# A change to a kernel

A Trainium2 kernel in Tile for eight cores. Each change is traced through the code before it is run; then its result is given, and at the end why.

## The inputs

From the reference program:

~~~python
D_MODEL = 1024
BATCH = 1
SEQ = 1024
DEPTH = 2
GRID_W = 64
ATTN_Q_HEADS = 8
ATTN_KV_HEADS = 2
ATTN_HEAD_DIM = 64
ATTN_WIDTH = ATTN_Q_HEADS * ATTN_HEAD_DIM
ATTN_KV_WIDTH = ATTN_KV_HEADS * ATTN_HEAD_DIM
Q_BLOCK = 128
RET_HEADS = 4
RET_HEAD_DIM = 128
RET_WIDTH = RET_HEADS * RET_HEAD_DIM
RET_CHUNK = 128
N_BRANCHES = 2
ROPE_THETA = 10000.0
EPS = 1e-6
IN_SPLITS = (ATTN_WIDTH, ATTN_KV_WIDTH, ATTN_KV_WIDTH, ATTN_WIDTH,
             RET_WIDTH, RET_WIDTH, RET_WIDTH, RET_WIDTH, N_BRANCHES * D_MODEL)
D_IN = sum(IN_SPLITS)
kernel_name = "hybrid_gqa_retention_gated_encoder"
_drawn_inputs = setup_float32
def setup_float32(seed: int = 0) -> dict:
    key = jax.random.key(0)
    ks = jax.random.split(key, 14)
    f32 = jnp.float32
    x = jax.random.normal(ks[0], (BATCH, SEQ, D_MODEL), f32)
    norm_g = 1.0 + 0.02 * jax.random.normal(ks[1], (DEPTH, D_MODEL), f32)
    w_in = jax.random.normal(ks[2], (DEPTH, D_MODEL, D_IN), f32) * D_MODEL ** -0.5
    attn_q_norm = 1.0 + 0.02 * jax.random.normal(ks[3], (DEPTH, ATTN_HEAD_DIM), f32)
    attn_k_norm = 1.0 + 0.02 * jax.random.normal(ks[4], (DEPTH, ATTN_HEAD_DIM), f32)
    base_logit = jnp.log(2.0 ** (5.0 + jnp.arange(RET_HEADS, dtype=f32)) - 1.0)
    ret_decay_fwd = base_logit[None] + 0.1 * jax.random.normal(ks[5], (DEPTH, RET_HEADS), f32)
    ret_decay_bwd = base_logit[None] + 0.1 * jax.random.normal(ks[6], (DEPTH, RET_HEADS), f32)
    ret_gn_w = 1.0 + 0.02 * jax.random.normal(ks[7], (DEPTH, RET_WIDTH), f32)
    w_branch_attn = jax.random.normal(ks[8], (DEPTH, ATTN_WIDTH, D_MODEL), f32) * ATTN_WIDTH ** -0.5
    w_branch_ret = jax.random.normal(ks[9], (DEPTH, RET_WIDTH, D_MODEL), f32) * RET_WIDTH ** -0.5
    w_out = jax.random.normal(ks[10], (DEPTH, D_MODEL, D_MODEL), f32) * D_MODEL ** -0.5
    final_norm_g = 1.0 + 0.02 * jax.random.normal(ks[11], (D_MODEL,), f32)
    return {"x": x, "norm_g": norm_g, "w_in": w_in, "attn_q_norm": attn_q_norm,
            "attn_k_norm": attn_k_norm, "ret_decay_fwd": ret_decay_fwd,
            "ret_decay_bwd": ret_decay_bwd, "ret_gn_w": ret_gn_w,
            "w_branch_attn": w_branch_attn, "w_branch_ret": w_branch_ret,
            "w_out": w_out, "final_norm_g": final_norm_g}
def setup_float32(seed=0):
    import zlib
    import numpy as np
    out = dict(_drawn_inputs(seed))
    spreads = {}
    factors = {'norm_g': 2.789,
     'attn_q_norm': 8.0,
     'attn_k_norm': 8.0,
     'ret_gn_w': 6.353,
     'final_norm_g': 2.831}
    for name, (base, spread) in spreads.items():
        noise = np.random.default_rng([zlib.crc32(name.encode()), seed]).standard_normal(out[name].shape)
        drawn = base * np.exp(spread * noise) if base else spread * noise
        out[name] = __import__('jax').numpy.asarray(drawn.astype(out[name].dtype))
    for name, factor in factors.items():
        out[name] = (out[name] * factor).astype(out[name].dtype)
    return out
def setup_inputs():
    return {k: jnp.asarray(v).astype(jnp.bfloat16) for k, v in setup_float32(0).items()}
~~~

## The kernel

This version passes the check below. Parts that the changes do not touch are left out, as marked.

~~~python
import numpy as np
from concourse import mybir, bass
from concourse.masks import make_identity
from concourse.libnrt import PhysicalAddress, get_dma_mask_from_physical, logical_to_physical_core_id
F32 = mybir.dt.float32
F16 = mybir.dt.float16
BF16 = mybir.dt.bfloat16
ALU = mybir.AluOpType
ACT = mybir.ActivationFunctionType
AX = mybir.AxisListType
P = 128
NR = 8
EPS = 1e-6
GROUP = [list(range(NR))]
QA, KA, VA, GA, QR, KR, VR, GR, GM = 0, 512, 640, 768, 1280, 1792, 2304, 2816, 3328
OFF_K, OFF_V, OFF_KR, OFF_VR, PAY = 0, 256, 388, 900, 1412
def input_shard_spec():
    return {"x": (None, ("core_a", "core_b"), None)}
def rope_tables():
# ... lines 20 to 22 left out
    for hd in (64, 128):
# ... lines 24 to 27 left out
        parts.append(np.stack([c, c], axis=2).reshape(1024, hd))
        parts.append(np.stack([-sn, sn], axis=2).reshape(1024, hd))
    return np.concatenate(parts, axis=1).astype(np.float16)
def kernel(tc, ins, outs):
    nc = tc.nc
    V, S, G, T = nc.vector, nc.scalar, nc.gpsimd, nc.tensor
    pid = nc.sync.partition_id()
    par = pid % 2
    rope_d = nc.inline_tensor(rope_tables(), name="rope_tab")
    rank_d = nc.inline_tensor((np.arange(NR, dtype=np.float32) * P).reshape(NR, 1), name="rank_tab")
    w_in, w_ba, w_br, w_o = ins["w_in"], ins["w_branch_attn"], ins["w_branch_ret"], ins["w_out"]
    dma_log = []
    def after(d, ins_):
# ... lines 41 to 50 stand in the diff
        return d
    with (
        tc.sbuf_pool(name="const", bufs=1) as cp,
        tc.sbuf_pool(name="wts", bufs=8) as wp,
        tc.sbuf_pool(name="work", bufs=1) as sp,
        tc.sbuf_pool(name="tmp", bufs=2) as tp,
        tc.psum_pool(name="psa", bufs=2) as pa,
        tc.psum_pool(name="psb", bufs=1) as pb,
        tc.psum_pool(name="psf", bufs=2) as pf,
        tc.psum_pool(name="pso", bufs=1) as po_,
        tc.manual_schedule(engines={mybir.EngineType.PE, mybir.EngineType.DVE, mybir.EngineType.Activation,
                                    mybir.EngineType.SP}),
    ):
        def t1k(shape, name):
            return tp.tile(shape, F16, name=name, tag="t1k", bufs=15)
        def t2k(shape, dt, name):
            return tp.tile(shape, dt, name=name, tag="t2k", bufs=3)
        rope = cp.tile([P, 2, 384], F16, name="rope")
        rk = cp.tile([P, 1], F32, name="rk")
        gn_rows = cp.tile([16, P], BF16, name="gn_rows")
        qkw = cp.tile([P, 2, 2, 64], BF16, name="qkw")
        dec = cp.tile([P, 2, 8], BF16, name="dec")
# ... lines 73 to 110 stand in the diff
            for nm, src in (("wba", w_ba[l]), ("wbr", w_br[l])):
                t = wp.tile([P, 2, 4, 512], BF16, name="wt", tag="w")
                v = src.rearrange("(k p) c -> p k c", p=P)
                for j, c in ((0, par * 512), (1, (1 - par) * 512)):
                    dd = ld(t[:, j], v[:, :, bass.ds(c, 512)])
                    if first:
                        after(dd, gate)
                    first = False
                d[nm] = t
            for j, c in ((0, par * 512), (1, (1 - par) * 512)):
                t = wp.tile([P, 4, 1024], BF16, name="wt", tag="w")
                for k2 in range(2):
# ... lines 123 to 128 stand in the diff
        ident = cp.tile([P, P], F16, name="ident")
        identb = cp.tile([16, 16], BF16, name="identb")
        mhalf = cp.tile([P, 8], F32, name="mhalf")
        kscale = cp.tile([P, 1], F32, name="kscale")
        wz = cp.tile([P, 512], F16, name="wz")
        V.memset(wz[:], 0.0)
        V.memset(mhalf[:], -0.5)
        V.memset(kscale[:], float(np.log(P ** -0.5)))
        iot = sp.tile([P, 8, P], F32, name="iot", tag="AT", bufs=2)
        G.iota(iot[:], pattern=[[-P, 8], [1, P]], base=0, channel_multiplier=-1, allow_small_or_imprecise_dtypes=True)
        make_identity(nc, ident32[:])
        pay = [cp.tile([P, PAY], F16, name=f"pay{l}") for l in range(2)]
        every = cp.tile([P, NR, PAY], F16, name="every")
        qT = cp.tile([65, 8, P], F16, name="qT")
        qrT = cp.tile([P, 4, P], F16, name="qrT")
        ug = cp.tile([P, 2, 512], F16, name="ug")
        tgR = cp.tile([P, 2, 512], F16, name="tgR")
        hTr = cp.tile([P, 8, P], F16, name="hTr")
        nmz = cp.tile([P, 8, 65], F16, name="nmz")
        G.memset(nmz[:], 0.0)
        for l in range(2):
            G.memset(pay[l][:, OFF_K:OFF_K + 256], 0.0)
            G.memset(pay[l][64:65, OFF_K:OFF_K + 256], 1.0)
            G.memset(pay[l][:, OFF_V:OFF_V + 132], 2.0)
        def keep_warm(n):
# ... lines 154 to 159 stand in the diff
        gT = cp.tile([P, 16], F32, name="gT")
        dpos = cp.tile([P, 8, P], F16, name="dpos")
        dneg = cp.tile([P, 8, P], F16, name="dneg")
        dm = cp.tile([P, 2, 4, 2, 2, P], F16, name="dm")
        atab = cp.tile([P, 2, 2, 2, 2, 64], F16, name="atab")
        x = cp.tile([P, 1024], F32, name="x")
        x16 = cp.tile([P, 1024], F16, name="x16")
        ssx = cp.tile([P, 2, 2], F32, name="ssx")
        def make_atab(l, t):
            sc = 0.125 if t == 0 else 1.0
            w_ = qkw[:, t, l, :]
            wv = w_.rearrange("p (a f j) -> p a f j", a=2, f=2)
            for m in range(2):
                V.scalar_tensor_tensor(atab[:, l, t, m, 0, :], rope[:, m, 0:64], sc, w_, ALU.mult, ALU.mult)
                sv = rope[:, m, 64:128].rearrange("p (a f j) -> p a f j", a=2, f=2)
# ... lines 175 to 180 stand in the diff
            eb = tp.tile([P, 8, P], F16, name="eb", bufs=2)
            S.activation(ef[:], dpos[:], ACT.Exp, scale=lg[:, i:i + 1], bias=kscale[:, 0:1])
            S.activation(eb[:], dneg[:], ACT.Exp, scale=nlg[:, 8 + i:9 + i], bias=kscale[:, 0:1])
            return h, ef, eb
        def mask_min(hm):
            h, ef, eb = hm
            s, hh = h // 2, h % 2
            for m in range(2):
                b = m ^ s
                V.tensor_tensor(dm[:, s, :, m, hh, :], ef[:, b::2, :], eb[:, b::2, :], ALU.min)
        def rstd_ms(ss, n, inv):
            ms = tp.tile([P, 8], F32, name="ms", bufs=4)
            r = tp.tile([P, 8], F32, name="rs", bufs=4)
            V.tensor_scalar(ms[:, 0:n], ss, inv, EPS, ALU.mult, ALU.add)
            with tc.high_priority():
                G.tensor_tensor(r[:, 0:n], ms[:, 0:n], mhalf[:, 0:n], ALU.pow)
            return r
        def rope_rot(dst, t, tabc, tabs, nh, hd):
            a = t1k([P, 512], "ra")
            b = t1k([P, 512], "rb")
# ... lines 201 to 204 left out
            V.tensor_tensor(av, tv, tabc.unsqueeze(1).to_broadcast([P, nh, hd]), ALU.mult)
# ... lines 206 to 208 left out
            for f in range(2):
                V.tensor_tensor(
                    b5[:, :, :, f, :], t5[:, :, :, 1 - f, :],
                    s4[:, :, f, :].unsqueeze(1).to_broadcast([P, nh, 2, q]), ALU.mult)
            V.tensor_tensor(dst, a[:, 0:n], b[:, 0:n], ALU.add)
        def sumsq(src, ss_col, eng):
            junk = t2k([P, 1024], F16, "junk")
            n = src.shape[-1]
            if eng == "act":
                S.activation(junk[:, 0:n], src, ACT.Square, accum_out=ss_col)
            else:
                V.tensor_tensor_reduce(junk[:, 0:n], src, src, 1.0, 0.0, ALU.mult, ALU.add, ss_col)
        def norm_pe(src, r):
            dg = tp.tile([P, P], F16, name="dg")
            V.tensor_scalar(dg[:], ident[:], r[:, 0:1], None, ALU.mult)
            pt = pa.tile([P, 8, P], F32, name="psa")
            for k in range(8):
# ... lines 226 to 236 stand in the diff
                r = lg_ % 8
                pd = logical_to_physical_core_id(lg_ - r + (r ^ 1), arm.node_id_4, trn_type="TRN2")
                yield r % 2, arm.pa, PhysicalAddress.from_phys(pd)
        def fused_pair(cc, sem, moves):
            for p_, me, peer in each_arm():
                ts = []
                for k, (dst, src0, src1) in enumerate(moves):
                    n = 8 // len(moves)
                    m0 = ((1 << n) - 1) << (k * n)
                    ts.append(bass.RemoteDMATransfer(
                        dma_engine_mask=m0, src=src0, dst=bass.Dst(dst(p_), rid=me.rid, pnc=me.pnc, write_sem=sem.sem)))
                    ts.append(bass.RemoteDMATransfer(
                        dma_engine_mask=m0 << 8, src=src1, dst=bass.Dst(dst(p_), rid=peer.rid, pnc=peer.pnc, write_sem=sem.sem)))
                cc.remote_dma_fused(ts)
        def to_peer(cc, sem, dst, src):
            for p_, me, peer in each_arm():
                cc.remote_dma(dst, src, remote_sem=sem, pid=peer.pnc, routing_id=peer.rid, dma_engine_mask=0xffff)
        dflat = dec[:].rearrange("p a b -> p (a b)")
        V.tensor_scalar(l1[:], dflat, -1.0, None, ALU.mult)
# ... lines 256 to 267 stand in the diff
            with tc.collective(replica_groups=GROUP, shared_outs=shared, sems=6) as cc:
                hTo = sp.tile([P, 8, P], F16, name="hTo")
                hTp = hTr
                if l == 0:
                    hTp = sp.tile([P, 8, P], F16, name="hTp", tag="goT")
                    ss0 = tp.tile([P, 8], F32, name="ss", bufs=4)
# ... lines 274 to 286 stand in the diff
                    make_atab(0, 1)
                    make_atab(0, 0)
                    V.tensor_scalar(dneg[:], iot[:], rk[:, 0:1], 0.0, ALU.add, ALU.min)
# ... lines 290 to 298 stand in the diff
                    to_peer(cc, cc.sems[4], hTr[:], hTo[:])
                    cc.wait_inc(cc.sems[4], 16, acquire=[hTr[:]])
                hTs = (hTo, hTp)
                def zmm(nm, m, c0, n, ps, ks=range(8)):
                    for k in ks:
                        T.matmul(ps, lhsT=hTs[m][:, k, :], rhs=w[nm][:, k, c0:c0 + n], start=(k == 0), stop=(k == 7))
                py = pay[l]
                qsT = sp.tile([64, 2, 4, P], F16, name="qsT")
                qsR = sp.tile([P, 2, 2, P], F16, name="qsR")
                ugs = sp.tile([P, 2, 512], F16, name="ugs", tag="mT")
                qro, qrr, kr_ = [None] * 2, [None] * 2, [None] * 2
                def sq_red(z, nh):
                    n = nh * 64
                    sq = t2k([P, 512], F32, "sq")
                    S.activation(sq[:, 0:n].rearrange("p (h d) -> p h d", h=nh), z, ACT.Square)
                    ss = tp.tile([P, 8], F32, name="ss", bufs=4)
                    return sq, ss
                def red_ms(sq, ss, nh):
                    V.tensor_reduce(ss[:, 0:nh], sq[:, 0:nh * 64].rearrange("p (h d) -> p h d", h=nh), AX.X, ALU.add)
                    return rstd_ms(ss[:, 0:nh], nh, 1.0 / 64)
                def q_copy(m, ps):
                    zq = t1k([P, 512], "zk")
                    S.copy(zq[:], ps[:, 0])
                    return zq
                def q_rope(m, zq):
                    qn = t1k([P, 256], "qn")
                    qrr[m] = t1k([P, 256], "krr")
                    rope_rot(qn[:], zq[:, 256:512], atab[:, l, 0, m, 0, :], atab[:, l, 0, m, 1, :], 4, 64)
                    rope_rot(qrr[m][:], zq[:, 0:256], rope[:, m, 128:256], rope[:, m, 256:384], 2, P)
                    return qn
                def q_scale(m, qn, rs):
                    qro[m] = t1k([P, 256], "qro")
                    V.tensor_tensor(
                        qro[m][:].rearrange("p (h d) -> p h d", h=4), qn[:].rearrange("p (h d) -> p h d", h=4),
                        rs[:, 0:4].unsqueeze(2).to_broadcast([P, 4, 64]), ALU.mult)
                def q_T(m):
                    pt = pb.tile([P, 6, P], F16, name="psb")
                    for h in range(4):
                        T.transpose(pt[0:64, 2 + h, :], qro[m][:, h * 64:(h + 1) * 64], ident[:])
                    for h in range(2):
                        T.transpose(pt[:, h, :], qrr[m][:, h * P:(h + 1) * P], ident[:])
                    V.tensor_copy(out=qsT[:, m], in_=pt[0:64, 2:6, :])
                    S.copy(qsR[:, m], pt[:, 0:2, :])
                def kr_copy(m, ps):
                    zr = t1k([P, 256], "zr")
                    S.copy(zr[:], ps[:, 0, 0:256])
                    S.copy(py[:, OFF_VR + m * 256:OFF_VR + (m + 1) * 256], ps[:, 0, 256:512])
                    kr_[m] = t1k([P, 256], "krr")
# ... lines 347 to 349 left out
                def kr_T():
                    pt = pb.tile([P, 2, 2, P], F16, name="psb")
                    for m in range(2):
                        for h in range(2):
                            T.transpose(pt[:, m, h, :], kr_[m][:, h * P:(h + 1) * P], ident[:])
                    return S.copy(py[:, OFF_KR:OFF_KR + 512].rearrange("p (m g q) -> p m g q", m=2, g=2), pt[:])
                def gg_out(m, ps):
                    th = t2k([P, 512], F32, "th")
                    S.activation(th[:], ps[:], ACT.Tanh, scale=0.5)
                    V.scalar_tensor_tensor(ugs[:, m], th[:], 1.0, ps[:], ALU.add, ALU.mult)
                def qslot():
                    return pa.tile([P, 2, 512], F32, name="psa")
                kps = pf.tile([P, 512], F32, name="psf")
                zk = t1k([P, 2, 128], "zk")
                def k_sq():
                    S.copy(zk[:], kps[:, 0:256].rearrange("p (m c) -> p m c", m=2))
                    r_ = sq_red(zk[:, :, 0:64], 2)
                    G.tensor_copy(out=py[:, OFF_V:OFF_V + 132].rearrange("p (m c) -> p m c", m=2)[:, :, 0:64], in_=zk[:, :, 64:128])
                    return r_
                def k_rope():
                    kn = t1k([P, 2, 64], "kn")
                    for m in range(2):
                        rope_rot(kn[:, m], zk[:, m, 0:64], atab[:, l, 1, m, 0, :], atab[:, l, 1, m, 1, :], 1, 64)
                    return kn
                zmm("kv", 0, 0, 128, kps[:, 0:128])
                if l == 0:
                    zmm("kv", 1, 0, 128, kps[:, 128:256])
                    sk = k_sq()
                    rsk = red_ms(*sk, 2)
                    kn = k_rope()
                q0 = qslot()
                zmm("q", 0, 0, 512, q0[:, 0])
                zq0 = q_copy(0, q0)
                sq0 = sq_red(zq0[:, 256:512].rearrange("p (h d) -> p h d", h=4), 4)
                if l == 1:
# ... lines 385 to 393 stand in the diff
                    rq0 = red_ms(*sq0, 4)
                    qn0 = q_rope(0, zq0)
                q1 = qslot()
                zmm("q", 1, 0, 512, q1[:, 0], range(0, 4) if l == 0 else range(8))
                def k_send():
# ... lines 399 to 405 stand in the diff
                if l == 0:
                    inca = k_send()
                    zmm("q", 1, 0, 512, q1[:, 0], range(4, 8))
# ... lines 409 to 414 stand in the diff
                    inca = k_send()
                rq1 = red_ms(*sq1, 4)
                q_T(0)
                qn1 = q_rope(1, zq1)
                zmm("kr", 0, 0, 512, r0_[:, 0], range(4, 8))
                zr0 = kr_copy(0, r0_)
                q_scale(1, qn1, rq1)
                r1_ = qslot()
                zmm("kr", 1, 0, 512, r1_[:, 0], range(0, 5))
                q_T(1)
                kr_rope(0, zr0)
                zmm("kr", 1, 0, 512, r1_[:, 0], range(5, 8))
                with tc.high_priority():
                    fused_pair(cc, cc.sems[1], [
# ... lines 429 to 439 stand in the diff
                cc.wait_inc(cc.sems[0], inca, acquire=[every[:, :, 0:OFF_KR]])
                cc.wait_inc(cc.sems[1], 16, acquire=[qT[:], qrT[:]])
                cc.wait_inc(cc.sems[5], incb, acquire=[every[:, :, OFF_KR:PAY]])
                load_late(l, w, gate)
                if l == 0:
                    wl = load_layer(1)
                ev = every
                goT = sp.tile([P, 8, P], F16, name="goT", tag="goT")
                goa = sp.tile([P, 512], F16, name="goa")
                tgL = sp.tile([P, 2, 512], F16, name="tgL", tag="tgL")
                tgs = sp.tile([P, 2, 512], F16, name="tgs", tag="tgs")
                def qk1(g, h):
                    ps = pa.tile([P, 2, 512], F32, name="psa")
                    for j in range(2):
                        T.matmul(ps[:, j], lhsT=qT[0:64, g * 4 + h, :],
                                 rhs=ev[0:64, g + 4 * j:g + 4 * j + 3:2, OFF_K:OFF_K + 256], start=True, stop=True)
                    V.tensor_reduce(nmz[:, g * 4 + h, 64:65], ps[:], AX.XY, ALU.max, negate=True)
                def nm_T(g):
                    pt = pb.tile([P, 4, P], F16, name="psb")
                    for h in range(4):
                        T.transpose(pt[0:65, h, :], nmz[:, g * 4 + h, :], ident[:])
                    V.tensor_copy(out=qT[64:65, g * 4:g * 4 + 4, :], in_=pt[64:65])
                PT = [None, None]
                def qk2(g, bs):
                    if PT[g] is None:
                        PT[g] = sp.tile([P, 4, 2, 4, P], F16, name="PT", tag="PT", bufs=2)
                    for b in bs:
                        j, m = b // 2, b % 2
                        ps = pf.tile([P, 512], F32, name="psf")
                        o = OFF_K + m * P
                        T.matmul(ps[:], lhsT=ev[0:65, 2 * j + g, o:o + P],
                                 rhs=qT[0:65, g * 4:g * 4 + 4, :], start=True, stop=True)
                        S.activation(PT[g][:, j, m].rearrange("p h q -> p (h q)"), ps[:], ACT.Exp)
                def av(g):
                    poa = po_.tile([P, 4, 65], F32, name="pso")
                    for h in range(4):
                        for j in range(4):
                            for m in range(2):
                                o = OFF_V + m * 66
                                T.matmul(poa[:, h, :], lhsT=PT[g][:, j, m, h, :], rhs=ev[:, 2 * j + g, o:o + 65],
                                         start=(j == 0 and m == 0), stop=(j == 3 and m == 1))
                    return poa
                def av_out(g, poa):
                    rec = tp.tile([P, 4, 1], F32, name="rec")
                    V.reciprocal(rec[:], poa[:, :, 64:65])
                    oa = t1k([P, 4, 64], "oa")
                    V.tensor_tensor(oa[:], poa[:, :, 0:64], rec[:].to_broadcast([P, 4, 64]), ALU.mult)
                    V.tensor_tensor(goa[:, g * 256:(g + 1) * 256], oa[:].rearrange("p h d -> p (h d)"),
                                    ug[:, g, 0:256], ALU.mult)
                def goa_T(g):
                    pt = pb.tile([P, 2, P], F16, name="psb")
                    for k in range(2):
                        T.transpose(pt[:, k, :], goa[:, g * 256 + k * P:g * 256 + (k + 1) * P], ident[:])
                    S.copy(goT[:, g * 2:g * 2 + 2, :], pt[:])
                ATs = [None, None]
                def ret_s(s, jj):
                    if ATs[s] is None:
                        ATs[s] = sp.tile([P, 4, 2, 2, P], F16, name="AT", tag="AT", bufs=2)
                    pr = pa.tile([P, 2, 2, 2, P], F32, name="psa")
                    for j2 in range(2):
                        j = jj * 2 + j2
                        for m in range(2):
                            for hh in range(2):
                                o = OFF_KR + (m * 2 + hh) * P
                                T.matmul(pr[:, j2, m, hh, :], lhsT=ev[:, 2 * j + s, o:o + P], rhs=qrT[:, s * 2 + hh, :],
                                         start=True, stop=True)
                    return pr
                def ret_m(s, jj, pr):
                    V.tensor_tensor(ATs[s][:, jj * 2:jj * 2 + 2], pr[:], dm[:, s, jj * 2:jj * 2 + 2], ALU.mult)
                def ret_av(s, por):
                    for hh in range(2):
                        for j in range(4):
                            for m in range(2):
                                o = OFF_VR + m * 256 + hh * P
                                T.matmul(por[:, s * 2 + hh, :], lhsT=ATs[s][:, j, m, hh, :], rhs=ev[:, 2 * j + s, o:o + P],
                                         start=(j == 0 and m == 0), stop=(j == 3 and m == 1))
                def gm_out(m, b, ps):
                    S.activation((tgL, tgs)[m][:, b], ps[:], ACT.Tanh, scale=0.5)
                qk1(0, 0)
                qk1(0, 1)
# ... lines 520 to 526 stand in the diff
                gg_out(1, g1_)
                fused_pair(cc, cc.sems[2], [(lambda p_: ug[:, p_, :], ugs[:, 0], ugs[:, 1])])
                cc.wait_inc(cc.sems[2], 16, acquire=[ug[:]])
                qk1(0, 3)
                mk.append(mask_exp(l, 2))
                mask_min(mk[1])
# ... lines 533 to 538 stand in the diff
                zmm("gm1", 1, 0, 512, ps[:], range(0, 2))
                qk2(0, (0, 1))
                qk1(1, 1)
                zmm("gm1", 1, 0, 512, ps[:], range(2, 4))
                qk2(0, (2, 3))
                qk1(1, 2)
                zmm("gm1", 1, 0, 512, ps[:], range(4, 6))
                qk2(0, (4, 5))
                qk1(1, 3)
                zmm("gm1", 1, 0, 512, ps[:], range(6, 8))
                qk2(0, (6, 7))
# ... lines 550 to 556 stand in the diff
                ret_m(0, 0, pr00)
                qk2(1, (0, 1))
                poa0 = av(0)
                pr01 = ret_s(0, 1)
                av_out(0, poa0)
                ret_m(0, 1, pr01)
                qk2(1, (2, 3))
                pr10 = ret_s(1, 0)
                mask_min(mk[3])
                ret_m(1, 0, pr10)
                qk2(1, (4, 5))
                goa_T(0)
                por = po_.tile([P, 4, P], F32, name="pso")
                ret_av(0, por)
# ... lines 571 to 587 stand in the diff
                    V.bn_stats(bst[:, h, :], orr[:, h, :])
# ... lines 589 to 671 stand in the diff
~~~

## The check

Each version is built for the chip and then run in the instruction-level simulator with its race detector on. The run must end, and the outputs must be finite and agree with the reference within bounds. A version can fail by a data race, a semaphore race, a deadlock, NaN or inf, wrong values, a read of memory that it has not written, or a refusal by the build. The simulator fills memory that was never written with NaN and refuses most reads of bytes that still belong to an earlier tile. Tile gives a tile its slot at its first write; tiles of one tag take their slots in the order in which the code first writes them, while other ready work may be reordered; a deadlock over slots is found when the kernel is built.

## Change 1, to the kernel above

~~~diff
--- before.py
+++ after.py
@@ -41,10 +41,10 @@
         tc.add_manual_dep(d.ins, ins_.ins.name,
                           mybir.DependencyInfo(mybir.DependencyClass.Sync, mybir.DependencyReason.DATA),
                           reason="load after exchange")
-    def ld(out, in_):
+    def ld(out, in_, depth=2):
         d = nc.sync.dma_start(out=out, in_=in_)
-        if len(dma_log) >= 2:
-            tc.add_manual_dep(d.ins, dma_log[-2].ins.name,
+        if len(dma_log) >= depth:
+            tc.add_manual_dep(d.ins, dma_log[-depth].ins.name,
                               mybir.DependencyInfo(mybir.DependencyClass.Sync, mybir.DependencyReason.DATA),
                               reason="bounded loads in flight")
         dma_log.append(d)
@@ -73,38 +73,36 @@
         gnw = cp.tile([P, 2, 512], BF16, name="gnw")
         fng = cp.tile([P, 1024], BF16, name="fng")
         xb = [sp.tile([P, 1024], BF16, name=f"xb{m}", tag=("tgL", "tgs")[m]) for m in range(2)]
-        nc.sync.dma_start(out=rk[:], in_=rank_d[bass.ds(pid, 1), :].to_broadcast([P, 1]))
         nc.sync.dma_start(out=xb[0][:], in_=ins["x"][0, bass.ds(par * P, P), :])
         nc.sync.dma_start(out=xb[1][:], in_=ins["x"][0, bass.ds((1 - par) * P, P), :])
         nc.scalar.dma_start(out=dec[:, 0, :], in_=ins["ret_decay_fwd"].rearrange("l h -> (l h)").partition_broadcast(P))
         nc.scalar.dma_start(out=dec[:, 1, :], in_=ins["ret_decay_bwd"].rearrange("l h -> (l h)").partition_broadcast(P))
+        nc.sync.dma_start(out=rk[:], in_=rank_d[bass.ds(pid, 1), :].to_broadcast([P, 1]))
         nc.scalar.dma_start(out=gn_rows[:], in_=ins["norm_g"].rearrange("l (k p) -> (l k) p", p=P))
-        def wload(src, cols, tag="w"):
+        def wload(src, cols, tag="w", depth=2):
             width = sum(n for _, n in cols)
             t = wp.tile([P, 8, width], BF16, name="wt", tag=tag, bufs=2 if tag == "wkv" else 8)
             v = src.rearrange("(k p) c -> p k c", p=P)
             o = 0
             for c, n in cols:
-                ld(t[:, :, o:o + n], v[:, :, bass.ds(c, n)])
+                ld(t[:, :, o:o + n], v[:, :, bass.ds(c, n)], depth)
                 o += n
             return t
         def load_layer(l):
             d = {}
             wi = w_in[l]
             d["kv"] = wload(wi, [(KA + par * 64, 64), (VA + par * 64, 64)], "wkv")
+            d["q"] = wload(wi, [(QR + par * 256, 256), (QA + par * 256, 256)])
             if l == 0:
                 nc.sync.dma_start(out=qkw[:, 0], in_=ins["attn_q_norm"].rearrange("l d -> (l d)").partition_broadcast(P))
                 nc.sync.dma_start(out=qkw[:, 1], in_=ins["attn_k_norm"].rearrange("l d -> (l d)").partition_broadcast(P))
                 nc.sync.dma_start(out=rope[:, 0], in_=rope_d[bass.ds(pid * P, P), :])
                 nc.sync.dma_start(out=rope[:, 1], in_=rope_d[bass.ds((pid // 2) * 256 + (1 - par) * P, P), :])
-            d["q"] = wload(wi, [(QR + par * 256, 256), (QA + par * 256, 256)])
             d["kr"] = wload(wi, [(KR + par * 256, 256), (VR + par * 256, 256)])
             d["gg"] = wload(wi, [(GA + par * 256, 256), (GR + par * 256, 256)])
-            if l == 0:
-                nc.sync.dma_start(out=gnw[:], in_=ins["ret_gn_w"].rearrange("l d -> (l d)").partition_broadcast(P))
             for b in range(2):
                 c0 = GM + b * 1024 + par * 512
-                d[f"gm{b}"] = wload(wi, [(c0, 256), (c0 + 256, 256)])
+                d[f"gm{b}"] = wload(wi, [(c0, 256), (c0 + 256, 256)], depth=2 - (l == 0))
             return d
         def load_late(l, d, gate):
             first = True
@@ -123,6 +121,7 @@
                     ld(t[:, k2 * 2:k2 * 2 + 2], w_o[l][bass.ds(c + k2 * 256, 256), :].rearrange("(k p) c -> p k c", p=P))
                 d[f"wo{j}"] = t
             if l == 0:
+                nc.sync.dma_start(out=gnw[:], in_=ins["ret_gn_w"].rearrange("l d -> (l d)").partition_broadcast(P))
                 nc.sync.dma_start(out=fng[:], in_=ins["final_norm_g"][:].partition_broadcast(P))
         wl = load_layer(0)
         ident32 = cp.tile([P, P], F32, name="ident32")
@@ -154,6 +153,7 @@
             ps = po_.tile([P, 512], F32, name="pso")
             for _ in range(n):
                 T.matmul(ps[:], lhsT=wz[:, 0:P], rhs=wz[:], start=True, stop=True)
+        junk1 = cp.tile([P, 1], F32, name="junk1")
         lg = cp.tile([P, 16], F32, name="lg")
         l1 = cp.tile([P, 16], F32, name="l1")
         nlg = cp.tile([P, 16], F32, name="nlg")
@@ -175,6 +175,12 @@
                 ov = atab[:, l, t, m, 1, :].rearrange("p (a f j) -> p a f j", a=2, f=2)
                 for f in range(2):
                     V.scalar_tensor_tensor(ov[:, :, f, :], sv[:, :, f, :], sc, wv[:, :, 1 - f, :], ALU.mult, ALU.mult)
+        def rstd_x(l):
+            ms = tp.tile([P, 8], F32, name="ms", bufs=4)
+            r = tp.tile([P, 8], F32, name="rs", bufs=4)
+            V.scalar_tensor_tensor(ms[:, 0:1], ssx[:, l, 1:2], 1.0 / 1024, ssx[:, l, 0:1], ALU.mult, ALU.add)
+            G.tensor_tensor(r[:, 0:1], ms[:, 0:1], mhalf[:, 0:1], ALU.pow)
+            return r
         def mask_exp(l, h):
             i = l * 4 + h
             ef = tp.tile([P, 8, P], F16, name="ef", bufs=2)
@@ -226,11 +232,9 @@
                 T.matmul(pt[:, k, :], lhsT=src[:, k * P:(k + 1) * P], rhs=dg[:], start=True, stop=True)
             return pt
         def norm_out(pt, l, dst):
-            for a, b in ((0, 2), (2, 5)):
+            for a, b in ((0, 2), (2, 5), (5, 8)):
                 V.tensor_tensor(dst[:, a:b], pt[:, a:b],
                                 gT[:, l * 8 + a:l * 8 + b].unsqueeze(2).to_broadcast([P, b - a, P]), ALU.mult)
-            for k in range(5, 8):
-                S.activation(dst[:, k], pt[:, k], ACT.Copy, scale=gT[:, l * 8 + k:l * 8 + k + 1])
         def each_arm():
             for arm in tc.SwitchCoreId([mybir.EngineType.Pool], n=256):
                 lg_ = arm.logical
@@ -256,12 +260,13 @@
         V.tensor_tensor(l1[:], l1[:], dflat, ALU.min)
         S.activation(l1[:], l1[:], ACT.Exp)
         S.activation(l1[:], l1[:], ACT.Ln, bias=1.0)
+        S.activation(junk1[:], kscale[:], ACT.Exp)
         V.tensor_copy(out=ident[:], in_=ident32[:])
         V.tensor_copy(out=identb[:], in_=ident32[0:16, 0:16])
         V.tensor_scalar(dpos[:], iot[:], rk[:, 0:1], 0.0, ALU.add, ALU.max)
         gps = pb.tile([P, 16], BF16, name="psb")
+        keep_warm(14)
         T.transpose(gps[:], gn_rows[:], identb[:])
-        keep_warm(14)
         for l in range(2):
             w = wl
             shared = [every[:], qT[:], qrT[:], ug[:], tgR[:], hTr[:]]
@@ -274,13 +279,13 @@
                     ss1 = tp.tile([P, 8], F32, name="ss", bufs=4)
                     sumsq(xb[0][:], ss0[:, 0:1], "dve")
                     r0 = rstd_ms(ss0[:, 0:1], 1, 1.0 / 1024)
-                    sumsq(xb[1][:], ss1[:, 0:1], "act")
+                    sumsq(xb[1][:], ss1[:, 0:1], "dve")
                     V.tensor_scalar(lg[:], dflat, 0.0, None, ALU.min)
                     V.tensor_tensor(lg[:], lg[:], l1[:], ALU.subtract)
                     V.tensor_scalar(nlg[:], lg[:], -1.0, None, ALU.mult)
                     V.tensor_copy(out=gT[:], in_=gps[:])
+                    r1 = rstd_ms(ss1[:, 0:1], 1, 1.0 / 1024)
                     pt0 = norm_pe(xb[0], r0)
-                    r1 = rstd_ms(ss1[:, 0:1], 1, 1.0 / 1024)
                     norm_out(pt0, l, hTo)
                     pt1 = norm_pe(xb[1], r1)
                     norm_out(pt1, l, hTp)
@@ -290,9 +295,7 @@
                     G.tensor_copy(out=x[:], in_=xb[0][:])
                 else:
                     keep_warm(10)
-                    ss = tp.tile([P, 8], F32, name="ss", bufs=4)
-                    V.tensor_tensor(ss[:, 0:1], ssx[:, 0, 0:1], ssx[:, 0, 1:2], ALU.add)
-                    r = rstd_ms(ss[:, 0:1], 1, 1.0 / 1024)
+                    r = rstd_x(0)
                     pt = norm_pe(x16, r)
                     keep_warm(4)
                     norm_out(pt, l, hTo)
@@ -385,9 +388,9 @@
                     zmm("kv", 1, 0, 128, kps[:, 128:256])
                     sk = k_sq()
                     rq0 = red_ms(*sq0, 4)
-                    qn0 = q_rope(0, zq0)
                     rsk = red_ms(*sk, 2)
                     kn = k_rope()
+                    qn0 = q_rope(0, zq0)
                 kro = t1k([P, 2, 64], "kro")
                 V.tensor_tensor(kro[:], kn[:], rsk[:, 0:2].unsqueeze(2).to_broadcast([P, 2, 64]), ALU.mult)
                 if l == 0:
@@ -399,7 +402,7 @@
                     pt = pb.tile([P, 4, P], F16, name="psb")
                     for m in range(2):
                         T.transpose(pt[0:64, m, :], kro[:, m], ident[:])
-                    V.tensor_copy(out=py[0:64, OFF_K:OFF_K + 256].rearrange("p (m c) -> p m c", m=2), in_=pt[0:64, 0:2, :])
+                    S.copy(py[0:64, OFF_K:OFF_K + 256].rearrange("p (m c) -> p m c", m=2), pt[0:64, 0:2, :])
                     with tc.high_priority():
                         return cc.remote_dma_broadcast_einops(every[:, :, 0:OFF_KR], py[:, 0:OFF_KR], remote_sem=cc.sems[0],
                                                               repeat="R p f -> S p R f")
@@ -409,6 +412,7 @@
                 q_scale(0, qn0, rq0)
                 zq1 = q_copy(1, q1)
                 sq1 = sq_red(zq1[:, 256:512].rearrange("p (h d) -> p h d", h=4), 4)
+                mk = [mask_exp(l, 0)]
                 r0_ = qslot()
                 zmm("kr", 0, 0, 512, r0_[:, 0], range(0, 4))
                 if l == 1:
@@ -429,11 +433,11 @@
                         (lambda p_: qT[0:64, p_ * 4:p_ * 4 + 4, :], qsT[:, 0], qsT[:, 1]),
                         (lambda p_: qrT[:, p_ * 2:p_ * 2 + 2, :], qsR[:, 0], qsR[:, 1])])
                 zr1 = kr_copy(1, r1_)
-                mk = [mask_exp(l, 0)]
                 kr_rope(1, zr1)
                 g0_ = pf.tile([P, 512], F32, name="psf")
                 zmm("gg", 0, 0, 512, g0_[:])
                 gate = kr_T()
+                mk.append(mask_exp(l, 1))
                 with tc.high_priority():
                     incb = cc.remote_dma_broadcast_einops(every[:, :, OFF_KR:PAY], py[:, OFF_KR:PAY], remote_sem=cc.sems[5],
                                                           repeat="R p f -> S p R f")
@@ -520,7 +524,6 @@
                 gg_out(0, g0_)
                 g1_ = pf.tile([P, 512], F32, name="psf")
                 zmm("gg", 1, 0, 512, g1_[:], range(0, 4))
-                mk.append(mask_exp(l, 1))
                 qk1(0, 2)
                 zmm("gg", 1, 0, 512, g1_[:], range(4, 8))
                 mask_min(mk[0])
@@ -533,6 +536,7 @@
                 ps = po_.tile([P, 512], F32, name="pso")
                 zmm("gm0", 1, 0, 512, ps[:])
                 gm_out(1, 0, ps)
+                mk.append(mask_exp(l, 3))
                 nm_T(0)
                 qk1(1, 0)
                 ps = po_.tile([P, 512], F32, name="pso")
@@ -550,7 +554,6 @@
                 gm_out(1, 1, ps)
                 to_peer(cc, cc.sems[3], tgR[:], tgs[:])
                 cc.wait_inc(cc.sems[3], 16, acquire=[tgR[:]])
-                mk.append(mask_exp(l, 3))
                 mask_min(mk[2])
                 pr00 = ret_s(0, 0)
                 nm_T(1)
@@ -571,17 +574,19 @@
                 pr11 = ret_s(1, 1)
                 ret_m(1, 1, pr11)
                 qk2(1, (6, 7))
-                ps = pf.tile([P, 512], F32, name="psf")
-                zmm("gm0", 0, 0, 512, ps[:])
-                gm_out(0, 0, ps)
+                ugw = sp.tile([P, 4, P], F16, name="ugw")
+                if l == 0:
+                    V.tensor_scalar(gnw[:], gnw[:], 0.5, None, ALU.mult)
+                G.tensor_tensor(ugw[:].rearrange("p (s h) c -> p s (h c)", s=2), ug[:, :, 256:512],
+                                gnw[:, l, :].rearrange("p (s c) -> p s c", s=2), ALU.mult)
+                gmp = pf.tile([P, 512], F32, name="psf")
+                zmm("gm0", 0, 0, 512, gmp[:], range(0, 3))
                 ret_av(1, por)
+                zmm("gm0", 0, 0, 512, gmp[:], range(3, 8))
                 orr = t2k([P, 4, P], F32, "orr")
                 S.copy(orr[:], por[:])
-                ugw = sp.tile([P, 2, 256], F16, name="ugw")
-                if l == 0:
-                    V.tensor_scalar(gnw[:], gnw[:], 0.5, None, ALU.mult)
-                G.tensor_tensor(ugw[:], ug[:, :, 256:512], gnw[:, l, :].rearrange("p (s c) -> p s c", s=2), ALU.mult)
-                gor = sp.tile([P, 512], F16, name="gor")
+                gm_out(0, 0, gmp)
+                gor = sp.tile([P, 4, P], F16, name="gor")
                 bst = tp.tile([P, 4, 6], F32, name="bst")
                 mv = tp.tile([P, 4, 2], F32, name="mv")
                 for h in range(4):
@@ -589,83 +594,95 @@
                 for h in range(4):
                     V.bn_aggr(mv[:, h, :], bst[:, h, :])
                 rr = rstd_ms(mv[:, :, 1], 4, 1.0)
-                ps = pf.tile([P, 512], F32, name="psf")
-                zmm("gm1", 0, 0, 512, ps[:], range(0, 4))
+                yr = t2k([P, 4, P], F32, "yr")
+                for h in range(4):
+                    V.scalar_tensor_tensor(yr[:, h, :], orr[:, h, :], mv[:, h, 0:1], ugw[:, h, :], ALU.subtract, ALU.mult)
                 poa1 = av(1)
-                zmm("gm1", 0, 0, 512, ps[:], range(4, 8))
-                gm_out(0, 1, ps)
                 av_out(1, poa1)
                 goa_T(1)
-                yr = t1k([P, 512], "yr")
-                for h in range(4):
-                    V.tensor_scalar(yr[:, h * P:(h + 1) * P], orr[:, h, :], mv[:, h, 0:1], rr[:, h:h + 1], ALU.subtract, ALU.mult)
-                V.tensor_tensor(gor[:], yr[:], ugw[:].rearrange("p s c -> p (s c)"), ALU.mult)
-                if l == 0:
-                    make_atab(1, 1)
-                    make_atab(1, 0)
-                pss = [pa.tile([P, 2, 512], F32, name="psa") for c in range(2)]
+                V.tensor_tensor(gor[:], yr[:], rr[:, 0:4].unsqueeze(2).to_broadcast([P, 4, P]), ALU.mult)
+                pa_t = [pf.tile([P, 512], F32, name="psf") for c in range(2)]
+                pr_t = [pa.tile([P, 512], F32, name="psa") for c in range(2)]
                 def branch(nm, c):
                     i = 0 if nm == "wba" else 1
                     for k in range(4):
-                        T.matmul(pss[c][:, i], lhsT=goT[:, 4 * i + k, :], rhs=w[nm][:, c, k, :], start=(k == 0), stop=(k == 3))
+                        T.matmul((pa_t, pr_t)[i][c][:], lhsT=goT[:, 4 * i + k, :], rhs=w[nm][:, c, k, :],
+                                 start=(k == 0), stop=(k == 3))
+                gmq = po_.tile([P, 512], F32, name="pso")
+                zmm("gm1", 0, 0, 512, gmq[:], range(0, 2))
+                branch("wba", 1)
                 branch("wba", 0)
-                branch("wba", 1)
+                tg = (tgL, tgR)
+                m0 = [t1k([P, 512], "m0") for c in range(2)]
+                m1 = [t1k([P, 512], "m1") for c in range(2)]
+                mm = [t1k([P, 512], "mm") for c in range(2)]
                 pt = pb.tile([P, 4, P], F16, name="psb")
                 for k in range(4):
-                    T.transpose(pt[:, k, :], gor[:, k * P:(k + 1) * P], ident[:])
+                    T.transpose(pt[:, k, :], gor[:, k, :], ident[:])
                 S.copy(goT[:, 4:8, :], pt[:])
+                for c in (1, 0):
+                    V.scalar_tensor_tensor(m0[c][:], tg[c][:, 0], 1.0, pa_t[c][:], ALU.add, ALU.mult)
+                zmm("gm1", 0, 0, 512, gmq[:], range(2, 6))
+                branch("wbr", 1)
                 branch("wbr", 0)
-                branch("wbr", 1)
+                zmm("gm1", 0, 0, 512, gmq[:], range(6, 8))
+                gm_out(0, 1, gmq)
                 mT = sp.tile([P, 8, P], F16, name="mT", tag="mT")
                 po = [pf.tile([P, 512], F32, name="psf") for c in range(2)]
-                tg = (tgL, tgR)
-                m0 = [t1k([P, 512], "m0") for c in range(2)]
-                for c in range(2):
-                    V.scalar_tensor_tensor(m0[c][:], tg[c][:, 0], 1.0, pss[c][:, 0], ALU.add, ALU.mult)
-                for c in range(2):
-                    m1 = t1k([P, 512], "m1")
-                    mm = t1k([P, 512], "mm")
-                    V.scalar_tensor_tensor(m1[:], tg[c][:, 1], 1.0, pss[c][:, 1], ALU.add, ALU.mult)
-                    V.tensor_tensor(mm[:], m0[c][:], m1[:], ALU.add)
+                for c in (1, 0):
+                    V.scalar_tensor_tensor(m1[c][:], tg[c][:, 1], 1.0, pr_t[c][:], ALU.add, ALU.mult)
+                    V.tensor_tensor(mm[c][:], m0[c][:], m1[c][:], ALU.add)
                     pt = pb.tile([P, 4, P], F16, name="psb")
                     for k in range(4):
-                        T.transpose(pt[:, k, :], mm[:, k * P:(k + 1) * P], ident[:])
+                        T.transpose(pt[:, k, :], mm[c][:, k * P:(k + 1) * P], ident[:])
                     S.copy(mT[:, c * 4:c * 4 + 4, :], pt[:])
                     for o in range(2):
                         cs = slice(o * 512, o * 512 + 512)
                         for k in range(4):
                             T.matmul(po[o][:], lhsT=mT[:, c * 4 + k, :], rhs=w[f"wo{c}"][:, k, cs],
-                                     start=(c == 0 and k == 0), stop=(c == 1 and k == 3))
+                                     start=(c == 1 and k == 0), stop=(c == 0 and k == 3))
+                if l == 0:
+                    make_atab(1, 1)
+                    make_atab(1, 0)
                 for c in range(2):
                     cs = slice(c * 512, c * 512 + 512)
                     V.scalar_tensor_tensor(x[:, cs], po[c][:], 0.5, x[:, cs], ALU.mult, ALU.add)
                     sumsq(x[:, cs], ssx[:, l, c:c + 1], "act")
-                    if l == 0:
+                V.tensor_scalar(ssx[:, l, 0:1], ssx[:, l, 0:1], 1.0 / 1024, EPS, ALU.mult, ALU.add)
+                if l == 0:
+                    for c in range(2):
+                        cs = slice(c * 512, c * 512 + 512)
                         V.tensor_copy(out=x16[:, cs], in_=x[:, cs])
         ysend = sp.tile([P, 1024], BF16, name="ysend", tag="tgL")
         xf = sp.tile([P, 1024], F32, name="xf", tag="AT", bufs=2)
         G.tensor_tensor(xf[:, 0:512], x[:, 0:512], fng[:, 0:512], ALU.mult)
         V.tensor_tensor(xf[:, 512:1024], x[:, 512:1024], fng[:, 512:1024], ALU.mult)
-        ss = tp.tile([P, 8], F32, name="ss", bufs=4)
-        V.tensor_tensor(ss[:, 0:1], ssx[:, 1, 0:1], ssx[:, 1, 1:2], ALU.add)
-        r = rstd_ms(ss[:, 0:1], 1, 1.0 / 1024)
+        r = rstd_x(1)
         V.tensor_scalar(ysend[:, 0:512], xf[:, 0:512], r[:, 0:1], None, ALU.mult)
         S.activation(ysend[:, 512:1024], xf[:, 512:1024], ACT.Copy, scale=r[:, 0:1])
-        yev = [wp.tile([P, NR, 512], BF16, name=f"yev{c}", tag="w") for c in range(2)]
-        with tc.collective(replica_groups=GROUP, shared_outs=[yev[0][:], yev[1][:]], sems=2) as cc:
+        yn = wp.tile([P, 3, 1024], BF16, name="yn", tag="w")
+        yf = [wp.tile([P, 4, 512], BF16, name=f"yf{c}", tag="w") for c in range(2)]
+        with tc.collective(replica_groups=GROUP, shared_outs=[yn[:], yf[0][:], yf[1][:]], sems=3) as cc:
             for arm in tc.SwitchCoreId([mybir.EngineType.Pool], n=256):
                 rank = arm.logical % 8
                 phys = [logical_to_physical_core_id(arm.logical - rank + k, arm.node_id_4, trn_type="TRN2") for k in range(8)]
                 root = PhysicalAddress.from_phys(phys[0])
                 masks = [get_dma_mask_from_physical(p, phys[0]) for p in phys]
-                for c in range(2):
-                    cs = slice(c * 512, c * 512 + 512)
-                    cc.remote_dma(yev[c][:, rank, :], ysend[:, cs], remote_sem=cc.sems[c], pid=root.pnc, routing_id=root.rid,
-                                  dma_engine_mask=masks[rank])
-                if rank == 0:
+                to_root = dict(pid=root.pnc, routing_id=root.rid, dma_engine_mask=masks[rank])
+                if 1 <= rank < 4:
+                    cc.remote_dma(yn[:, rank - 1, :], ysend[:], remote_sem=cc.sems[0], **to_root)
+                elif rank >= 4:
                     for c in range(2):
-                        cc.wait_inc(cc.sems[c], sum(bin(k).count("1") for k in masks), acquire=[yev[c][:]])
+                        cc.remote_dma(yf[c][:, rank - 4, :], ysend[:, c * 512:c * 512 + 512], remote_sem=cc.sems[1 + c], **to_root)
+                else:
+                    cnt = [bin(k).count("1") for k in masks]
+                    cc.wait_entry_barrier(synchronizes=[yn[:], yf[0][:], yf[1][:]])
+                    cc.wait_inc(cc.sems[0], sum(cnt[1:4]), acquire=[yn[:]])
+                    cc.wait_inc(cc.sems[1], sum(cnt[4:]), acquire=[yf[0][:]])
+                    cc.wait_inc(cc.sems[2], sum(cnt[4:]), acquire=[yf[1][:]])
+        ov = outs[0][0].rearrange("(r p) c -> p r c", p=P)
         with tc.If(pid < 1):
+            nc.sync.dma_start(out=ov[:, 0, :], in_=ysend[:])
+            nc.sync.dma_start(out=ov[:, 1:4, :], in_=yn[:])
             for c in range(2):
-                cs = slice(c * 512, c * 512 + 512)
-                nc.sync.dma_start(out=outs[0][0].rearrange("(r p) c -> p r c", p=P)[:, :, cs], in_=yev[c][:])
+                nc.sync.dma_start(out=ov[:, 4:8, c * 512:c * 512 + 512], in_=yf[c][:])
~~~

### Trace

1. The diff, in order.
   - `ld` and `wload` gain `depth`; the gm loads of layer 0 use depth 1.
   - The `rk` load moves behind the two x loads. `d["q"]` moves ahead of the qkw/rope loads. The `gnw` load moves to `load_late`.
   - New `junk1` [P,1] and an Exp into it. New `rstd_x`.
   - `norm_out` runs wholly on VectorE. `keep_warm(14)` precedes the gps transpose.
   - Layer 0's second sumsq goes to VectorE and r1 moves up. Layer 1 uses `rstd_x(0)`.
   - In layer 1 `qn0` follows `kn`. The k_send copy goes to ScalarE.
   - `mask_exp` of heads 0, 1 and 3 moves earlier (tags ef, eb, bufs=2).
   - Epilogue: ugw, gmp, gmq, yr (t2k), gor, pa_t (psf), pr_t (psa); column half c=1 goes before c=0; ssx is folded in place; make_atab(1, ..) moves.
   - Output gather: yn, yf, three semaphores, an explicit entry barrier.

2. Loads. With depth 1 a load waits on `dma_log[-1]`; the guard `len(dma_log) >= depth` keeps the index valid. Each edge points to an earlier load on the same queue, so no cycle forms. `2 - (l == 0)` gives 1, then 2.

3. Does the moved gnw load arrive before its use, or can the SP queue block it? `load_late(0)` is traced before the epilogue's `V.tensor_scalar(gnw[:], ...)`, so Tile sees write then read.
   Tag w has 8 slots. Layer 0 takes q, kr, gg, gm0, gm1, wba, wbr, wo0 (8), and wo1 takes the ninth, which needs one release. q's last matmuls precede `load_late`, so wo1 proceeds and gnw follows it. Layer 1's loads stand behind gnw; those that wait for gm0, wba or wbr to be released hold up nothing that layer 0 needs. No loop exists.

4. Start-up. `junk1` reads kscale, set by VectorE's memset above; nobody reads junk1. `keep_warm` writes a pso tile from wz, already zeroed; gps is in psb, so the swap only reorders two independent groups. r1 has its own ms/rs tiles (bufs=4), and ss1 is written by VectorE before it.
   In `norm_out`, (5,8) reads pt slices 5..7, all in the second bank; gT is SBUF, so there is one PSUM input, within the Trainium skill's "PSUM — Partial Sum Buffer" rule of at most one PSUM tensor input per VectorE instruction.

5. Variance of x. Per layer, c=0 and c=1 fill ssx columns 0 and 1 on ScalarE, then column 0 becomes ss0/1024 + EPS. `rstd_x` computes ss1/1024 + column 0, so the sum is the mean square plus one EPS. EPS is not counted twice, and column 0 is folded once per layer since l indexes it. mhalf holds -0.5 for the pow.

6. Mask tiles, two slots each. Order: exp0, exp1, min0, exp2, min1, exp3, min2, min3. exp2 takes exp0's slot after min0; exp3 takes exp1's slot after min1. In layer 1, exp0 needs layer 0's min2 and exp1 needs min3, both earlier. `mk = [mask_exp(l, 0)]` now precedes every append, so indices 0..3 match heads 0..3. dpos, dneg, lg and nlg are written above the first call. No ScalarE wait points to later VectorE work.

7. k_send on ScalarE writes `py[0:64, OFF_K:OFF_K + 256]`, fp16 SBUF, from pt in PSUM; row 64 keeps its 1.0 and the broadcast follows the write. In layer 1, exp0 may stand ahead of it on the queue, which depends on no k data. qn0 after kn only changes VectorE order.

8. PSUM slots in the epilogue.
   - pso (1): por, poa1, gmq. poa1 needs orr's copy, which needs `ret_av(1, por)`, earlier on TensorE. gmq needs av_out's reads of poa1. VectorE's queue before av_out has bn_stats, rr and yr, all fed by orr, not by gmq.
   - psf (2): gmp, pa_t[1], pa_t[0], po[0], po[1]. gmp is freed by `gm_out(0, 0, gmp)`; pa_t by the m0 operations, which precede the po matmuls' inputs.
   - psa (2): pr_t[1], pr_t[0] follow pr11, freed by ret_m. A 2 KiB tile fits a 4 KiB slot.
   The list order of pa_t differs from write order, but slots go by first write, so this is harmless.

9. Is any accumulation cut by interleaving? gmp is written ks 0..2, then ret_av in pso, then 3..7. gmq runs 0..1, 2..5, 6..7 around branch and transpose work in psf, psa and psb. Each open group owns its bank; start is at k=0 and stop at k=7. By "PSUM — Partial Sum Buffer" a `first_mm` clears only its own bank, so the others survive. po starts at c=1,k=0 and stops at c=0,k=3, matching loop order (1, 0). po[0] and po[1] are separate banks.

10. Can c=1/c=0 meet a gate half too soon? `m0[0]` reads tgL[:,0], written by gm_out(0,0) above. `m1[0]` reads tgL[:,1], written by gm_out(0,1), traced before. c=1 uses tgR, acquired by the sems[3] wait. mT, wo{c} and wba's c index stay consistent.

11. Retention output. Formerly (orr-mean)*rr*ugw; now (orr-mean)*ugw in fp32 yr, then times rr per head: the same product. ugw [P,4,P] viewed as "p s (h c)" is 2×256, matching ug[:, :, 256:512]. ugw runs on GpSimd over SBUF only. orr and yr take two of three t2k slots. t1k holds six m tiles plus oa, below 15. goT[4:8] is copied before both wbr branches.

12. make_atab(1, ..) writes atab[:,1] at the end of layer 0; its first read is layer 1's rope. rope and qkw loads are long issued. hTo's last reader, gm1 ks 6..7, is tracked before layer 1's norm_out.

13. Gather. Rank 1..3 writes yn[rank-1], rank 4..7 writes yf[c][rank-4]; rank 0 takes the else arm. Waits are cnt[1:4] on sems[0] and cnt[4:] on sems[1] and sems[2], so each is the sum of exactly its senders' increments. Rank 0 no longer sends, yet calls `wait_entry_barrier` over all three buffers. yn (6 KiB) and two yf (4 KiB) fit 8 KiB w slots; the three oldest layer 1 tiles still held, after wo1 took q's slot, are kr, gg and gm0, finished by then. Output rows 0, 1:4, 4:8 cover all eight, with shapes 1024, 3×1024 and 4×512. ysend's row is local.

14. Weighing. No fault survives. The riskiest new access is root's read of yn and yf without a send of its own; it is closed by `cc.wait_entry_barrier(synchronizes=[yn[:], yf[0][:], yf[1][:]])` with the three counted waits. SBUF growth is a few bytes for junk1. The remaining doubt is how the builder treats the root arm that never sends. The forecast is a pass.

Verdict before the run: it passes the check (chance of passing: 80 in 100).

### Result

The version passed the check.

## Why change 1 passed

A near version produced NaN or inf:

~~~text
concourse.bass_interp.WorkerFailure: Worker process crashed during simulation: 3 (exit code 1)
Worker 3 raised bass_rust.NonfiniteError: yr_1597 has 2 nonfinite elements, 0.0030517578125%
~~~

From that version to this one:

~~~diff
--- before.py
+++ after.py
@@ -595,5 +595,5 @@
                     V.bn_aggr(mv[:, h, :], bst[:, h, :])
                 rr = rstd_ms(mv[:, :, 1], 4, 1.0)
-                yr = t1k([P, 4, P], "yr")
+                yr = t2k([P, 4, P], F32, "yr")
                 for h in range(4):
                     V.scalar_tensor_tensor(yr[:, h, :], orr[:, h, :], mv[:, h, 0:1], ugw[:, h, :], ALU.subtract, ALU.mult)
~~~

The fragile place is the retention output. The old code formed `(orr - mean) * rr` into an fp16 `yr`. Normalising over 128 columns bounds each element by about sqrt(127), or 11.3, so fp16 held it, and the gate `ugw` came afterwards. The new code multiplies the unnormalised difference by the gate first: `V.scalar_tensor_tensor(yr[:, h, :], orr[:, h, :], mv[:, h, 0:1], ugw[:, h, :], ALU.subtract, ALU.mult)`. `rr` enters only in `V.tensor_tensor(gor[:], yr[:], rr[:, 0:4]...)`. So `yr` carries the raw retention scale times the gate.

What keeps this right is `yr = t2k([P, 4, P], F32, "yr")`. The near version differs only there: `t1k` gives an F16 tile. Its message names `yr_1597` with 2 nonfinite elements on worker 3; 2 of 128 × 512 = 65536 is the printed 0.0030517578125%. The operands are the same in both versions and the F32 tile passed with finite products, so two products exceeded fp16's largest finite value, 65504; the message prints no values. The rule is the fp16 range, from the number format and the code's dtype; no skill page states it.

In fp32 the product is finite, and `rr` brings it down before the fp16 `gor` is written. How VectorE on a chip rounds an fp16 overflow was not run.

The trace in hindsight. The forecast was right. Step 11 decided it, but only partly: it notes "(orr-mean)*ugw in fp32 yr, then times rr per head: the same product", which names the protecting dtype without asking what range the product has before `rr`. The near run shows that range was the real risk. Step 14 instead called the root's gather the riskiest access; its "remaining doubt is how the builder treats the root arm that never sends" is settled by the pass, for the build and the simulator only. Step 13's barrier reasoning rested on that unknown. The w-slot order of steps 3 and 13, the mask order of step 6 and the ssx folding of step 5 recount correctly.

To carry over. When a change moves a normalising factor such as `rr` after another multiplication, check the range of the intermediate tile against its dtype, not only that the algebraic product is unchanged.
